# A change to a kernel

A Trainium2 kernel in raw Bass. Each change is traced through the code before it is run; then its result is given, and at the end why.

## The inputs

From the reference program:

~~~python
D_MODEL = 1024
BATCH = 1
SEQ = 128
DEPTH = 2
DEC_BATCH = 1
DEC_SEQ = 512
PAST_LEN = 128
GRID_W = 64
N_BRANCH = 4
BR_W = 512
H_A = 4
DK_A = 128
DV_A = 128
CHUNK = 64
CONV_K = 3
HY_BANDS = 16
HY_EMB = 1 + 2 * HY_BANDS
HY_FF = 64
H_C = 4
DH_C = 128
WIN_R = 8
WIN_C = 16
H_D = 4
DQK_D = 64
DV_D = 128
Q_BLOCK = 128
ROPE_BASE = 10000.0
EPS = 1e-6
N_A = 4 * BR_W + 4 * H_A
N_B = 4 * BR_W
N_C = 4 * BR_W
N_D = 4 * BR_W
N_IN = N_A + N_B + N_C + N_D
kernel_name = 'hybrid_prefix_diffusion_trunk_step'
~~~

The reference program's inputs, by name, type and shape:

~~~text
x_prompt: float32 [1, 128, 1024]
x_sample: float32 [1, 512, 1024]
state_gdn: float32 [1, 2, 2, 4, 128, 128]
cache_nat_kv: float32 [1, 2, 2, 4, 128, 128]
cache_diff_kv: float32 [1, 2, 2, 4, 128, 128]
c: float32 [1, 1024]
c_ctx: float32 [1024]
w_mod: float32 [2, 1024, 3072]
b_mod: float32 [2, 3072]
g_pre: float32 [2, 1024]
g_post: float32 [2, 1024]
w_in: float32 [2, 1024, 8208]
gdn_conv: float32 [2, 3, 1536]
gdn_a_log: float32 [2, 2, 4]
gdn_dt_bias: float32 [2, 2, 4]
gdn_norm: float32 [2, 128]
hy_conv: float32 [2, 3, 1536]
hy_w1: float32 [2, 33, 64]
hy_b1: float32 [2, 64]
hy_w2: float32 [2, 64, 64]
hy_b2: float32 [2, 64]
hy_w3: float32 [2, 64, 1024]
hy_b3: float32 [2, 1024]
hy_decay: float32 [2, 1024]
hy_skip: float32 [2, 2, 512]
nat_rpb: float32 [2, 4, 15, 31]
diff_lam: float32 [2, 4, 64]
diff_norm: float32 [2, 128]
w_branch: float32 [2, 4, 512, 1024]
w_merge: float32 [2, 1024, 4096]
b_merge: float32 [2, 4096]
w_out: float32 [2, 1024, 1024]
~~~

## The kernel

This version passes the check below. Parts that the changes do not touch are left out, as marked.

~~~python
import concourse.bass as bass
from concourse import mybir
from contextlib import ExitStack
import math
import numpy as np
DEPTH, D, NT, SAMPLE, PROMPT = 2, 1024, 640, 512, 128
TILES, KT, HEADS, W = 5, 8, 4, 128
GRID_W, WIN_R, WIN_C = 64, 8, 16
BANDS, HY_EMB, HY_FF = 16, 33, 64
EPS = 1e-6
LEVELS = 7
SP1 = NT + 1
CONV_TILE = [0, 128, 256, 384, 513]
# ... lines 14 to 24 left out
def program(nc, I, O):
    f32, f32r, u8 = mybir.dt.float32, mybir.dt.float32r, mybir.dt.uint8
    ALU, ACT, AX = mybir.AluOpType, mybir.ActivationFunctionType, mybir.AxisListType
    ctx = ExitStack()
    with ctx:
        def sb(name, shape, dt=f32):
            return ctx.enter_context(nc.sbuf_tensor(name, [shape[0], int(np.prod(shape[1:]))], dt))
# ... lines 32 to 52 left out
        level, level_v = view(level_t, LEVELS, 384), view(level_now, 3, 128)
# ... lines 54 to 75 left out
        stat = sb("stat", [128, 64])
        AREA = 16800
        area = sb("area", [128, AREA])
# ... lines 79 to 87 left out
        psum_a = [ctx.enter_context(nc.psum_tensor(f"proj{i}", [128, 1024], f32)) for i in range(2)]
        M = ctx.enter_context(nc.psum_tensor("mix", [128, 2048], f32))
# ... lines 90 to 97 left out
            def at(self, layer, n):
                return layer * (self.per * self.step) + n * self.step + self.first
        def held(eng):
            eng.sem_inc(passed[eng.engine.name], 1)
        def per_unit(name, k=1, step=1, first=0):
            return Signal(name, HEADS * k, step=step, first=first)
# ... lines 104 to 135 left out
        hid_sin = Signal("hid_sin", 2)
        dec_ready_l = Signal("decay_abs_ready", 1)
        A_conv, A_qkv = per_unit("A_conv", 3), per_unit("A_qkv")
        A_tr, A_tm, A_ss, A_rn = per_unit("A_tr"), per_unit("A_tm"), per_unit("A_ss", 2), per_unit("A_rn", 2)
# ... lines 140 to 146 stand in the diff
        A_s_out, A_stored = per_unit("A_s_out", step=16), per_unit("A_stored")
        A_o, A_ot, A_y = per_unit("A_o"), per_unit("A_ot"), per_unit("A_y")
        B_const = [Signal(f"B_const{i}", 1, step=16) for i in range(4)]
        B_conv = per_unit("B_conv", 3)
        B_win, B_filt_mm, B_filt = per_unit("B_win"), per_unit("B_filt_mm"), per_unit("B_filt")
        B_h_mm, B_h = per_unit("B_h_mm"), per_unit("B_h")
        B_tr, B_vt, B_u, B_y0, B_inv = (per_unit(n, 2) for n in ("B_tr", "B_vt", "B_u", "B_yf", "B_inv"))
        B_z1, B_y = per_unit("B_z1"), per_unit("B_y")
        def attention(n, dma, once, each):
            return {**{k: per_unit(f"{n}_{k}", step=16) for k in dma}, **{k: per_unit(f"{n}_{k}") for k in once},
                    **{k: per_unit(f"{n}_{k}", 5) for k in each}}
        C = attention("C", ("in0", "in1", "in2", "kv0", "kv1"), ("tr", "vt", "pv", "y", "stored"),
                      ("s", "mx", "p", "pn", "pt_mm", "pt"))
        Dd = attention("D", ("in0", "in1", "kv0", "kv1"), ("tr", "vt", "rope", "ss", "rn", "on", "ot", "y", "stored"),
                       ("s", "p", "pn", "pt_mm", "pt", "pv", "o"))
# ... lines 162 to 186 left out
        A_tmv = a.take(3, TILES, 128)
        kqn = a.take(TILES, 2, 128)
        kqT = a.take(TILES, 2, 128)
        g1 = a.take(2, TILES, 128)
        dec = a.take(2, TILES, 128)
        decT = a.take(2, TILES, 128)
        X = a.take(2, TILES, 128)
        XT = a.take(2, TILES, 128)
        Qn = a.take(2, TILES, 128)
# ... lines 196 to 199 left out
        Rk = view(area, 2, TILES, 128, at=643)
        o_tm = view(area, TILES, 128, at=643 + 2 * NT)
        kd = view(area, 2, TILES, 128, at=A_L0 + NT)
# ... lines 203 to 216 left out
        qT, kT, vT, gT = c_.take(NT), c_.take(NT), c_.take(NT), c_.take(NT)
        v_t = c_.take(TILES, 128)
        k_p = c_.take(128)
        ctx_k, ctx_v = c_.take(128), c_.take(128)
        bias = c_.take(BIAS_W)
        s_buf = c_.take(4, NT)
        PT = c_.take(TILES, 512)
        PTp = c_.take(128)
        d_o = c_.take(TILES, 128)
# ... lines 226 to 230 left out
                return (MOD_BLOCKS + n) // RING + 1
            return n // RING + (MOD_BLOCKS // RING + 1)
        def base(b):
# ... lines 234 to 239 stand in the diff
            eng.wait_ge(started, 1)
        block = ctx.enter_context(nc.Block())
        @block.sync
        def _(sp):
            for s in Signal.all:
                if s.per and s.first:
                    sp.sem_inc(s.sem, s.first)
# ... lines 247 to 249 left out
            with sp.Fori(0, DEPTH) as layer:
                def load(slot, src):
                    sp.dma_start(raw[:, slot, :, :], src.rearrange("p (k c) -> p k c", k=KT)).then_inc(raw_in[slot].sem, raw_in[slot].step)
# ... lines 253 to 280 left out
        def _(pool):
            P = nc.gpsimd
            start(pool)
            for dst, src in ((ident, I["ident"]), (ones, I["ones"]), (tri_t, I["tri"]), (strict_t, I["strict"]),
                             (area, I["level"]), (swap, I["swap"]), (dist, I["dist"]), (small_t, I["small"]),
                             (vecs_t, I["vecs"]), (cond_raw, I["cond"])):
                pool.dma_start(dst[:, :] if dst is not area else dst[:, 0:LEVELS * 384], src).then_inc(consts_in.sem, 16)
            P.memset(neg_half[:, :], -0.5)
            P.memset(raw_t[:, :], 0.0).then_inc(raw_zero.sem, raw_zero.step)
            pool.dma_start(O["x"][0:SAMPLE, :], I["x_sample"]).then_inc(x_out.sem, 16)
            pool.dma_start(O["x"][SAMPLE:NT, :], I["x_prompt"]).then_inc(x_out.sem, 16)
# ... lines 292 to 294 left out
            def power(layer, start_sig, n_wait, done_sig, cols):
                pool.wait_ge(start_sig.sem, start_sig.at(layer, n_wait))
                held(pool)
                P.tensor_tensor(stat[:, 0:cols], stat[:, 0:cols], neg_half[:, 0:cols], ALU.pow).then_inc(done_sig.sem, done_sig.step)
            with pool.Fori(0, DEPTH) as layer:
# ... lines 300 to 311 left out
                with pool.Fori(0, HEADS) as h:
# ... lines 313 to 323 left out
                    last.then_inc(A_x0.sem, A_x0.step)
# ... lines 325 to 333 left out
                for i, (dst, src) in enumerate(((F_s, "F_s"), (F_p, "F_p"), (Fi_s, "Fi_s"), (Fi_p, "Fi_p"))):
                    pool.dma_start(dst, I[src].rearrange("p (a b) -> p a b", b=dst.shape[-1]) if len(dst.shape) == 3
                                                 else I[src].rearrange("p (a b c) -> p a b c", b=6, c=128)).then_inc(B_const[i].sem, B_const[i].step)
# ... lines 337 to 340 left out
                with pool.Fori(0, HEADS) as h:
                    pool.wait_ge(C["y"].sem, C["y"].at(layer, h))
                    held(pool)
                    pool.dma_start(ctx_k, I["nat_kT"][layer, h, :, :]).then_inc(C["in0"].sem, C["in0"].step)
# ... lines 345 to 359 left out
                with pool.Fori(0, HEADS) as h:
                    pool.wait_ge(Dd["y"].sem, Dd["y"].at(layer, h))
                    held(pool)
                    pool.dma_start(ctx_k, I["diff_kT"][layer, h, :, :]).then_inc(Dd["in0"].sem, Dd["in0"].step)
# ... lines 364 to 384 left out
        def _(pe):
# ... lines 386 to 388 left out
            def mm(out, l, r, start=True, stop=True):
                return T.matmul(out, l, r, start=start, stop=stop)
            def tr(out, src):
                return T.transpose(out, src, ident[:, :])
# ... lines 393 to 401 left out
            def project(layer, n, p, static, pstatic, parts=None):
# ... lines 403 to 409 left out
                def piece(i):
                    last = product(*args, part=range(i * KT // parts, (i + 1) * KT // parts))
                    if i == parts - 1:
                        last.then_inc(block_done.sem, block_done.step)
                return piece
            with pe.Fori(0, DEPTH) as layer:
# ... lines 416 to 429 left out
                for j in range(2):
                    src = feat[0:HY_EMB, :] if j == 0 else hid_tmp[0:HY_FF, 0, :]
# ... lines 432 to 436 left out
                    mm(M[0:HY_FF, SAMPLE:NT], w, src[:, SAMPLE:NT]).then_inc(hid_mm.sem, hid_mm.step)
# ... lines 438 to 460 left out
                mm(M[:, 576:616], ones[:, :], g).then_inc(gc_mm.sem, gc_mm.step)
                def unit(b, h, j, parts=None):
                    return project(layer, h * UNIT + (base(b) + j), h * UNIT + (pbase(b) + j), j, j, parts)
                pe.wait_ge(ab_done.sem, ab_done.at(layer, 1))
                held(pe)
                with pe.Fori(0, HEADS) as h:
                    unit(0, h, 2)
                    unit(0, h, 3)
                    pe.wait_ge(A_y.sem, A_y.at(layer, h))
                    pe.wait_ge(A_qkv.sem, A_qkv.at(layer, h + 1))
                    for w in range(3):
                        for t in range(TILES):
# ... lines 473 to 478 stand in the diff
                        if d:
                            pe.wait_ge(A_dec.sem, A_dec.at(layer, h * 2 + 1))
                        mm(M[:, 0:512], tri[:, d, :], g1[:, d, 0:4, :])
                        mm(M[:, 512:640], tri[:, d, :], g1[:, d, 4, :])
# ... lines 483 to 489 stand in the diff
                        for j in range(2):
                            last = tr(M[:, 256 * t + 128 * j:256 * t + 128 * j + 128], kqn[:, t, j, :])
                    last.then_inc(A_kqt_mm.sem, A_kqt_mm.step)
                    pe.wait_ge(A_kqt.sem, A_kqt.at(layer, h + 1))
                    for t in range(TILES):
                        last = mm(M[:, 256 * t:256 * t + 256], kqT[:, t, 0, :], kqT[:, t, :, :])
                    last.then_inc(A_gram.sem, A_gram.step)
                    pe.wait_ge(A_x0.sem, A_x0.at(layer, h + 1))
# ... lines 498 to 520 stand in the diff
                            last = mm(M[:, 512 * d + 128 * t:512 * d + 128 * t + 128], Rk[:, d, t, :], XT[:, d, t, :])
                    last.then_inc(A_wt_mm.sem, A_wt_mm.step)
                    pe.wait_ge(A_s_in.sem, A_s_in.at(layer, h + 1))
                    pe.wait_ge(A_wt.sem, A_wt.at(layer, h + 1))
                    piece = unit(0, h, 5, 4)
                    for n in range(5):
# ... lines 527 to 529 left out
                        for d, t in enumerate(ts):
                            o = M[:, 1024 + 128 * d:1152 + 128 * d]
                            last = mm(o, XT[:, d, t, :], Rv[:, d, t, :], True, n == 4)
# ... lines 533 to 550 left out
                def merge(b, y_sig):
                    pe.wait_ge(y_sig.sem, y_sig.at(layer, HEADS))
                    held(pe)
                    def pair(i, q, ahead=True):
                        n = i * 6 + (base(b) + HEADS * UNIT + 3 * q)
                        p = i * 4 + (pbase(b) + HEADS * UNIT + 2 * q)
                        step = i * 4 + (8 * b + 2 * q)
                        pe.wait_ge(hi_ready.sem, hi_ready.at(layer, n + 3))
                        pe.wait_ge(lo_ready.sem, lo_ready.at(layer, n + 3))
                        for s in range(2):
                            pe.wait_ge(merged_step.sem, merged_step.at(layer, step + s - 1))
                            last = product(q, y_hi, y_lo, HEADS, HEADS * s, M[:, 1024 * s:1024 * s + NT])
                            last.then_inc(*((br_mm.sem, br_mm.step) if s == 0 else (block_done.sem, block_done.step)))
                        if ahead:
                            project(layer, n + 3, p + 2, q + 1, 0)
                            project(layer, n + 4, p + 3, q + 2, 1)
# ... lines 567 to 587 left out
                with pe.Fori(0, HEADS) as h:
# ... lines 589 to 598 left out
                    for r in range(2):
                        if r == 0:
                            pe.wait_ge(B_conv.sem, B_conv.at(layer, h * 3 + 1))
                            src = [B_c[:, 0, x:x + 128] for x in CONV_TILE]
                        else:
                            pe.wait_ge(B_z1.sem, B_z1.at(layer, h + 1))
                            src = [z1[:, 128 * t:128 * t + 128] for t in range(TILES)]
# ... lines 606 to 618 left out
                with pe.Fori(0, HEADS) as h:
# ... lines 620 to 625 left out
                    tr(M[:, 1664:1792], kT[:, SAMPLE:NT]).then_inc(C["tr"].sem, C["tr"].step)
                    for i in range(3):
                        pe.wait_ge(C[f"in{i}"].sem, C[f"in{i}"].at(layer, h + 1))
                    def scores(m):
# ... lines 630 to 632 left out
                        if m < 4:
                            mm(M[:, 0:512], q, kT[:, 0:SAMPLE])
                            mm(M[:, 512:640], q, ctx_k).then_inc(C["s"].sem, C["s"].step)
                        else:
                            mm(M[:, 512:640], q, kT[:, SAMPLE:NT]).then_inc(C["s"].sem, C["s"].step)
# ... lines 638 to 655 left out
                    mm(M[:, 512:640], v_t[:, 4, :], PTp).then_inc(C["pv"].sem, C["pv"].step)
                merge(2, C["y"])
                with pe.Fori(0, HEADS) as h:
# ... lines 659 to 664 left out
                    for t in range(TILES):
                        tr(M[:, 1024 + 128 * t:1152 + 128 * t], vT[:, 128 * t:128 * t + 128])
                    tr(M[:, 1664:1792], kT[:, SAMPLE:NT]).then_inc(Dd["tr"].sem, Dd["tr"].step)
                    for i in range(2):
                        pe.wait_ge(Dd[f"in{i}"].sem, Dd[f"in{i}"].at(layer, h + 1))
                    unit(3, h, 3)
# ... lines 671 to 673 left out
                    def scores(m):
                        if m:
                            pe.wait_ge(Dd["p"].sem, Dd["p"].at(layer, h * 5 + m))
                        for i in range(2):
# ... lines 678 to 705 stand in the diff
                        last = tr(M[:, 128 * t:128 * t + 128], d_o[:, t, :])
                    last.then_inc(Dd["ot"].sem, Dd["ot"].step)
                merge(3, Dd["y"])
                def back(n):
# ... lines 710 to 712 left out
                    for t in range(TILES):
                        last = tr(M[:, 1024 * (n % 2) + 128 * t:1024 * (n % 2) + 128 * t + 128],
# ... lines 715 to 728 left out
        def _(act):
            A = nc.scalar
# ... lines 731 to 733 left out
            A.activation(cond[:, :], cond_raw[:, :], ACT.Silu).then_inc(cond_ready.sem, cond_ready.step)
            def copy(out, x, scale=1.0):
                return A.activation(out, x, ACT.Copy, scale=scale)
            def split_hi(layer, n, static):
# ... lines 738 to 740 left out
                copy(w_hi[:, s, :, :], raw[:, r, :, :]).then_inc(hi_ready.sem, hi_ready.step)
            def taken(instruction):
                instruction.then_inc(proj_taken.sem, proj_taken.step)
            with act.Fori(0, DEPTH) as layer:
# ... lines 745 to 749 left out
                A.activation(lam_s[:, 2:4], lam_s[:, 0:2], ACT.Exp).then_inc(lam_e.sem, lam_e.step)
                for j in range(2):
                    act.wait_ge(hid_arg.sem, hid_arg.at(layer, j + 1))
                    out = hid_tmp[0:HY_FF, 0, :] if j == 0 else hid_t[0:HY_FF, :]
                    A.activation(out, hid_tmp[0:HY_FF, 0, :], ACT.Sin).then_inc(hid_sin.sem, hid_sin.step)
# ... lines 755 to 773 left out
                A.drain()
                A.activation(ab(8), ab(8), ACT.Ln, bias=1.0).then_inc(ab_l.sem, ab_l.step)
# ... lines 776 to 778 left out
                A.activation(ab(4), ab(7), ACT.Exp).then_inc(gc_e.sem, gc_e.step)
# ... lines 780 to 791 left out
                with act.Fori(0, HEADS) as h:
# ... lines 793 to 795 left out
                    A.activation(A_c, A_c, ACT.Silu).then_inc(A_qkv.sem, A_qkv.step)
                    p = head_block(0, h, 3)
                    act.wait_ge(A_y.sem, A_y.at(layer, h))
                    taken(A.activation(A_zb, p[:, 0:NT], ACT.Silu))
                    act.wait_ge(A_tr.sem, A_tr.at(layer, h + 1))
                    copy(A_tmv[:, :, 0:4, :], M[:, 0:1536].rearrange("p (w t c) -> p w t c", w=3, t=4))
                    copy(A_tmv[:, :, 4, :], M[:, 1536:1920].rearrange("p (w c) -> p w c", w=3)).then_inc(A_tm.sem, A_tm.step)
                    for d in range(2):
                        act.wait_ge(A_rel.sem, A_rel.at(layer, h * 2 + (d + 1)))
                        A.activation(dec[:, d, :, :], M[:, 0:NT].rearrange("p (t c) -> p t c", t=5), ACT.Exp)
                        A.activation(decT[:, d, :, :], M[:, 1024:1024 + NT].rearrange("p (t c) -> p t c", t=5), ACT.Exp).then_inc(A_dec.sem, A_dec.step)
# ... lines 807 to 819 stand in the diff
                        act.wait_ge(A_va.sem, A_va.at(layer, h * 5 + (n + 1)))
                        copy(vn, M[:, 1024:1280].rearrange("p (d c) -> p d c", d=2)).then_inc(A_vn.sem, A_vn.step)
                    unit_hi(0, h, 7)
                def merge(b):
                    def pair(i, q, ahead=True):
                        n = i * 6 + (base(b) + HEADS * UNIT + 3 * q)
                        step = i * 4 + (8 * b + 2 * q)
                        for s in range(2):
                            act.wait_ge(block_done.sem, block_done.at(layer, n + s + 1))
                            act.wait_ge(merged_step.sem, merged_step.at(layer, step + s - 1))
                            taken(A.activation(gate_sg[:, s, :], psum_a[s][:, 0:NT], ACT.Sigmoid,
                                               bias=vecs[:, layer, bass.ds(i * 4 + (V_BMERGE + 8 * b + 2 * q + s), 1)]))
                        for j in range(4, 7 if ahead else 5):
                            split_hi(layer, n + j, q + j)
# ... lines 834 to 844 left out
                with act.Fori(0, HEADS) as h:
# ... lines 846 to 852 left out
                    copy(Hf, M[:, 0:2048].rearrange("p (f o c) -> p f o c", f=8, o=2)).then_inc(B_h.sem, B_h.step)
                    p = head_block(1, h, 3)
                    for r in range(2):
                        act.wait_ge(B_tr.sem, B_tr.at(layer, h * 2 + (r + 1)))
                        copy(vt_b, M[:, 1024:1664].rearrange("p (t c) -> p t c", t=5)).then_inc(B_vt.sem, B_vt.step)
                        if r == 0:
                            A.activation(B_gb[:, 0:SAMPLE + 1], p[:, 0:SAMPLE + 1], ACT.Silu)
                            A.drain()
# ... lines 861 to 863 left out
                def evacuate(b, X_, h):
                    for j, dst in enumerate((qT, kT, vT)):
                        taken(copy(dst, head_block(b, h, j)[:, 0:NT], (128.0 if b == 2 else 64.0) ** -0.5 if j == 0 else 1.0))
                    act.wait_ge(X_["tr"].sem, X_["tr"].at(layer, h + 1))
                    act.wait_ge(X_["stored"].sem, X_["stored"].at(layer, h))
                    copy(v_t, M[:, 1024:1664].rearrange("p (t c) -> p t c", t=5))
                    copy(k_p, M[:, 1664:1792]).then_inc(X_["vt"].sem, X_["vt"].step)
# ... lines 871 to 874 left out
                with act.Fori(0, HEADS) as h:
                    evacuate(2, C, h)
                    def probs(m):
                        act.wait_ge(C["mx"].sem, C["mx"].at(layer, h * 5 + (m + 1)))
                        cols = slice(0 if m < 4 else SAMPLE, NT)
                        A.activation(s_buf[:, m % 2, cols], s_buf[:, m % 2, cols], ACT.Exp, bias=stat[:, m:m + 1],
                                               accum_out=stat[:, 8 + m:9 + m]).then_inc(C["p"].sem, C["p"].step)
                    probs(0)
                    gate(2, C, h)
                    for m in range(5):
# ... lines 885 to 887 left out
                        if m < 4:
                            copy(PT[:, :, 128 * m:128 * m + 128], M[:, 1024:1664].rearrange("p (t c) -> p t c", t=5)).then_inc(C["pt"].sem, C["pt"].step)
                        else:
                            copy(PTp, M[:, 1536:1664]).then_inc(C["pt"].sem, C["pt"].step)
# ... lines 892 to 895 left out
                with act.Fori(0, HEADS) as h:
                    evacuate(3, Dd, h)
                    gate(3, Dd, h)
                    def probs(m):
                        if m >= 2:
                            act.wait_ge(Dd["pt_mm"].sem, Dd["pt_mm"].at(layer, h * 5 + (m - 1)))
# ... lines 902 to 908 stand in the diff
                    for m in range(5):
                        act.wait_ge(Dd["pt_mm"].sem, Dd["pt_mm"].at(layer, h * 5 + (m + 1)))
                        if m:
                            act.wait_ge(Dd["pv"].sem, Dd["pv"].at(layer, h * 5 + m))
                        f = 0 if m < 4 else 4
                        copy(PT[:, f:TILES, 0:128], M[:, 128 * f:NT].rearrange("p (t c) -> p t c", c=128)).then_inc(Dd["pt"].sem, Dd["pt"].step)
# ... lines 915 to 927 left out
                copy(gate_b, M[:, 0:2048].rearrange("p (g c) -> p g c", g=2)).then_inc(gate_bc.sem, gate_bc.step)
                for t in range(TILES):
                    A.drain()
# ... lines 931 to 933 left out
        def _(dve):
# ... lines 935 to 939 left out
            V.tensor_copy(level_t[:, :], area[:, 0:LEVELS * 384]).then_inc(level_cast.sem, level_cast.step)
            def tt(out, a_, b_, op):
                return V.tensor_tensor(out, a_, b_, op)
            def mul(out, a_, b_):
                return tt(out, a_, b_, ALU.mult)
            def add(out, a_, b_):
                return tt(out, a_, b_, ALU.add)
            def fence():
                held(dve)
                dve.drain()
            def over(v, *shape):
                return v.to_broadcast([128, *shape])
            def per_tile(cols):
                return over(cols.unsqueeze(2), TILES, 128)
# ... lines 954 to 967 left out
            def rms(layer, tile, sq, ss, rn, n_ss, done):
# ... lines 969 to 972 left out
                V.tensor_scalar(stat[:, 0:5], stat[:, 0:5], 1.0 / 128, EPS, ALU.mult, ALU.add).then_inc(ss.sem, ss.step)
                dve.wait_ge(rn.sem, rn.at(layer, n_ss))
                mul(tile, tile, per_tile(stat[:, 0:5])).then_inc(done.sem, done.step)
            with dve.Fori(0, DEPTH) as layer:
# ... lines 977 to 981 left out
                V.tensor_reduce(lam_s[:, 0:2], tmp640[:, 0:128].rearrange("p (a c) -> p a c", a=2), AX.X, ALU.add).then_inc(lam_v.sem, lam_v.step)
                dve.wait_ge(x_ss.sem, x_ss.at(layer, 1))
                V.tensor_scalar(stat[:, 0:5], stat[:, 0:5], 1.0 / D, EPS, ALU.mult, ALU.add).then_inc(x_sq.sem, x_sq.step)
# ... lines 985 to 993 left out
                mul(lam_s[:, 5:6], lam_s[:, 5:6], vec(V_DIFF)).then_inc(lam_v.sem, lam_v.step)
# ... lines 995 to 998 left out
                mul(gate_post, mod[:, 16:24, :].rearrange("p k g -> p g k"), over(vec(V_POST, 8).unsqueeze(1), 2, 8)).then_inc(mod_ready.sem, mod_ready.step)
# ... lines 1000 to 1023 left out
                src = M[:, 0:80].rearrange("p (t d k h) -> p k d h t", t=5, d=2, k=2)
# ... lines 1025 to 1028 left out
                V.scalar_tensor_tensor(ab(8), ab(6), -1.0, ab(6), ALU.mult, ALU.max).then_inc(ab_v.sem, ab_v.step)
# ... lines 1030 to 1034 left out
                V.scalar_tensor_tensor(ab(0).rearrange("p (a t) -> p a t", t=5), ab(6).rearrange("p (a t) -> p a t", t=5), -1.0,
                                               over(exp_alog[:, :].unsqueeze(2), 8, 5), ALU.mult, ALU.mult).then_inc(ab_v.sem, ab_v.step)
# ... lines 1037 to 1042 left out
                mul(ab(5), ab(1), ab(2)).then_inc(ab_done.sem, ab_done.step)
                def convolve(out, h, first, sig):
# ... lines 1045 to 1049 left out
                    V.scalar_tensor_tensor(out, pad[:, 2:2 + SP1], w(2), out, ALU.mult, ALU.add).then_inc(sig.sem, sig.step)
                with dve.Fori(0, HEADS) as h:
                    def col(i, d, t=None):
                        if t is None:
                            return ab_s[:, bass.ds(h * 5 + (40 * i + 20 * d), 5)]
                        return ab_s[:, bass.ds(h * 5 + (40 * i + 20 * d + t), 1)]
# ... lines 1056 to 1060 left out
                    for d in range(2):
                        last = mul(g1[:, d, :, :], per_tile(col(0, d)), all_tiles(strict[:, d, :]))
                    last.then_inc(A_g1.sem, A_g1.step)
                    unit_lo(layer, 0, h, 5)
                    dve.wait_ge(A_tm.sem, A_tm.at(layer, h + 1))
                    mul(sq_a.rearrange("p (a c) -> p a c", c=128), A_tmv[:, 0:2, :, :].rearrange("p w t c -> p (w t) c"),
                        A_tmv[:, 0:2, :, :].rearrange("p w t c -> p (w t) c"))
                    fence()
# ... lines 1069 to 1090 stand in the diff
                    for d in range(2):
                        mul(dec[:, d, :, :], dec[:, d, :, :], gram[:, :, 0, :])
# ... lines 1093 to 1099 stand in the diff
                        fence()
# ... lines 1101 to 1115 stand in the diff
                        fence()
                        oa = [M[:, 1536 + 128 * d:1664 + 128 * d] for d in range(2)]
                        if n < 4:
                            for d, t in enumerate(ts):
                                V.scalar_tensor_tensor(S[:, d, :], S[:, d, :], col(4, d, t), M[:, 1792 + 128 * d:1920 + 128 * d], ALU.mult, ALU.add)
                                V.scalar_tensor_tensor(o_tm[:, t, :], M[:, 1280 + 128 * d:1408 + 128 * d], col(2, d, t), o_tm[:, t, :], ALU.mult, ALU.add)
                            fence()
                            for d, t in enumerate(ts):
# ... lines 1124 to 1138 left out
                def merge(b):
                    def pair(i, q, ahead=True):
                        n = i * 6 + (base(b) + HEADS * UNIT + 3 * q)
                        p = i * 4 + (pbase(b) + HEADS * UNIT + 2 * q)
                        for s in range(2):
                            if s == 0:
                                dve.wait_ge(br_mm.sem, br_mm.at(layer, i * 2 + (4 * b + q + 1)))
                            else:
                                dve.wait_ge(block_done.sem, block_done.at(layer, n + 3))
                            dve.wait_ge(proj_taken.sem, proj_taken.at(layer, p + s + 1))
                            br, out = M[:, 1024 * s:1024 * s + NT], merged[:, i * 4 + (2 * q + s), :]
                            if b == 0:
                                last = mul(out, gate_sg[:, s, :], br)
                            else:
                                fence()
                                mul(tmp640[:, :], gate_sg[:, s, :], br)
                                fence()
                                last = add(out, out, tmp640[:, :])
                            last.then_inc(merged_step.sem, merged_step.step)
                            if s == 0:
                                split_lo(layer, n + 4, q + 4)
                        if ahead:
                            split_lo(layer, n + 5, q + 5)
                            split_lo(layer, n + 6, q + 6)
# ... lines 1163 to 1171 left out
                V.scalar_tensor_tensor(dec_abs, dec_abs, -1.0, dec_abs, ALU.mult, ALU.max).then_inc(dec_ready_l.sem, dec_ready_l.step)
                parts = ((slice(0, SAMPLE), slice(0, SAMPLE)), (slice(SAMPLE, NT), slice(SAMPLE + 1, SP1)))
                with dve.Fori(0, HEADS) as h:
# ... lines 1175 to 1178 left out
                    mul(filt, M[:, 0:1280].rearrange("p (t c) -> p t c", t=5), win).then_inc(B_filt.sem, B_filt.step)
# ... lines 1180 to 1220 left out
                with dve.Fori(0, HEADS) as h:
                    unit_lo(layer, 2, h, 4)
                    dve.wait_ge(C["in2"].sem, C["in2"].at(layer, h + 1))
                    def logits(m):
# ... lines 1225 to 1232 left out
                        V.tensor_reduce(stat[:, m:m + 1], s if m < 4 else s[:, SAMPLE:NT], AX.X, ALU.max, negate=True).then_inc(C["mx"].sem, C["mx"].step)
                    logits(0)
                    unit_lo(layer, 2, h, 5)
                    for m in range(5):
# ... lines 1237 to 1241 left out
                        cols = slice(0 if m < 4 else SAMPLE, NT)
                        V.tensor_scalar(s_buf[:, m % 2, cols], s_buf[:, m % 2, cols], stat[:, 16 + m:17 + m], None, ALU.mult).then_inc(C["pn"].sem, C["pn"].step)
# ... lines 1244 to 1250 left out
                with dve.Fori(0, HEADS) as h:
# ... lines 1252 to 1254 left out
                    dve.wait_ge(Dd["tr"].sem, Dd["tr"].at(layer, h + 1))
                    for i, x_ in enumerate((qT, kT)):
                        mul(rope_tmp, M[:, 512 * i:512 * i + 512], sinT)
                        mul(x_[:, 0:SAMPLE], x_[:, 0:SAMPLE], cosT)
                        fence()
                        last = add(x_[:, 0:SAMPLE], x_[:, 0:SAMPLE], rope_tmp)
                        if i == 0:
                            fence()
                    last.then_inc(Dd["rope"].sem, Dd["rope"].step)
                    unit_lo(layer, 3, h, 5)
                    def maxima(m):
# ... lines 1266 to 1276 stand in the diff
                        first = 0 if m < 4 else SAMPLE
                        sums, rec = stat[:, 16 + 2 * m:18 + 2 * m], stat[:, 32 + 2 * m:34 + 2 * m]
                        p0, p1 = s_buf[:, 2 * (m % 2), first:NT], s_buf[:, 2 * (m % 2) + 1, first:NT]
                        V.reciprocal(rec, sums)
                        fence()
# ... lines 1282 to 1291 stand in the diff
                    unit_lo(layer, 3, h, 6)
                    dve.wait_ge(Dd["ot"].sem, Dd["ot"].at(layer, h + 1))
                    fence()
                    V.scalar_tensor_tensor(tmp640[:, :], M[:, 0:NT], lam_s[:, 5:6], gT, ALU.mult, ALU.mult)
# ... lines 1296 to 1312 left out
                V.tensor_scalar(stat[:, 0:5], stat[:, 0:5], 1.0 / D, EPS, ALU.mult, ALU.add).then_inc(y_sq.sem, y_sq.step)
# ... lines 1314 to 1320 left out
def layouts(x):
    f = lambda n: np.ascontiguousarray(np.asarray(x[n]))
    A = np.ascontiguousarray
# ... lines 1324 to 1334 left out
    rows = lambda v: np.broadcast_to(v.reshape(1, DEPTH, -1), (128, DEPTH, v.size // DEPTH))
# ... lines 1336 to 1373 left out
def constants():
# ... lines 1375 to 1379 left out
    for s in range(LEVELS):
        lower = ((r >> (s + 1)) == (c >> (s + 1))) & (((r >> s) & 1) == 1) & (((c >> s) & 1) == 0)
# ... lines 1382 to 1420 left out
    I = {k[3:]: nc.dram_tensor(k, v.shape, mybir.dt.from_np(v.dtype), kind="ExternalInput").ap() for k, v in arrays.items()}
# ... lines 1422 to 1429 left out
~~~

## The check

Each version is built for the chip and then run in the instruction-level simulator with its race detector on. The run must end, and the outputs must be finite and agree with the reference within bounds. A version can fail by a data race, a semaphore race, a deadlock, NaN or inf, wrong values, a read of memory that it has not written, or a refusal by the build. The simulator fills memory that was never written with NaN and refuses most reads of bytes that still belong to an earlier tile.

## Change 1, to the kernel above

~~~diff
--- before.py
+++ after.py
@@ -140,7 +140,7 @@
         A_g1, A_rel, A_dec, A_kqn = per_unit("A_g1"), per_unit("A_rel", 2), per_unit("A_dec", 2), per_unit("A_kqn")
         A_kqt_mm, A_kqt, A_gram = per_unit("A_kqt_mm"), per_unit("A_kqt"), per_unit("A_gram")
         A_x0, A_lat = per_unit("A_x0"), per_unit("A_lat")
-        A_q, A_qn, A_d = per_unit("A_q", 3 * LEVELS), per_unit("A_qn", 3 * LEVELS), per_unit("A_d", 3 * LEVELS)
+        A_q, A_qn, A_d = per_unit("A_q", 3 * (LEVELS - 1)), per_unit("A_qn", 3 * LEVELS), per_unit("A_d", 3 * LEVELS)
         A_x = per_unit("A_x", 3 * LEVELS, first=3)
         A_wt_mm, A_wt, A_s_in = per_unit("A_wt_mm"), per_unit("A_wt"), per_unit("A_s_in", step=16)
         A_va, A_vn, A_sb, A_su = per_unit("A_va", 5), per_unit("A_vn", 5), per_unit("A_sb", 5), per_unit("A_su", 5)
@@ -234,6 +234,7 @@
             return b * BRANCH_BLOCKS
         def pbase(b):
             return b * BRANCH_PROJ
+        D_scores = (psum_a[1][:, 0:NT], M[:, 1024:1024 + NT])
         N_CONST = 10 * 16
         started = ctx.enter_context(nc.semaphore("started"))
         def start(eng):
@@ -473,6 +474,7 @@
                             col = 512 * w + 128 * t if t < 4 else 1536 + 128 * w
                             last = tr(M[:, col:col + 128], A_c[:, w, CONV_TILE[t]:CONV_TILE[t] + 128])
                     last.then_inc(A_tr.sem, A_tr.step)
+                    unit(0, h, 4)
                     pe.wait_ge(A_tm.sem, A_tm.at(layer, h + 1))
                     pe.wait_ge(A_g1.sem, A_g1.at(layer, h + 1))
                     for d in range(2):
@@ -483,7 +485,6 @@
                         for t in range(TILES):
                             last = mm(M[:, 1024 + 128 * t:1152 + 128 * t], g1[:, d, t, :], tri[:, d, :])
                         last.then_inc(A_rel.sem, A_rel.step)
-                    unit(0, h, 4)
                     pe.wait_ge(A_kqn.sem, A_kqn.at(layer, h + 1))
                     pe.wait_ge(A_dec.sem, A_dec.at(layer, h * 2 + 2))
                     for t in range(TILES):
@@ -498,23 +499,31 @@
                     pe.wait_ge(A_lat.sem, A_lat.at(layer, h + 1))
                     held(pe)
                     groups = ([(0, t) for t in range(4)], [(1, t) for t in range(4)], [(0, 4), (1, 4)])
-                    with pe.Fori(0, LEVELS) as lv:
-                        e = h * (3 * LEVELS) + lv * 3
-                        for gi, grp in enumerate(groups):
-                            pe.wait_ge(A_x.sem, A_x.at(layer, e + (gi + 1 - 3)))
-                            for j, (d, t) in enumerate(grp):
-                                last = mm(M[:, 512 * gi + 128 * j:512 * gi + 128 * j + 128], dec[:, d, t, :], XT[:, d, t, :])
-                            last.then_inc(A_q.sem, A_q.step)
+                    def level_products(e, kind="inner"):
+                        if kind != "first":
+                            for gi, grp in enumerate(groups):
+                                pe.wait_ge(A_x.sem, A_x.at(layer, e + (gi + 1 - 3)))
+                                for j, (d, t) in enumerate(grp):
+                                    last = mm(M[:, 512 * gi + 128 * j:512 * gi + 128 * j + 128], dec[:, d, t, :], XT[:, d, t, :])
+                                last.then_inc(A_q.sem, A_q.step)
                         for gi, grp in enumerate(groups):
                             pe.wait_ge(A_qn.sem, A_qn.at(layer, e + (1, 3, 3)[gi]))
-                            if gi == 2:
+                            if gi == 2 and kind == "inner":
                                 pe.wait_ge(A_x.sem, A_x.at(layer, e + 1))
                             a0, b0 = ((1536, 0), (512, 1024), (1536, 1792))[gi]
+                            if kind == "inner":
+                                for j, (d, t) in enumerate(grp):
+                                    mm(M[:, a0 + 128 * j:a0 + 128 * j + 128], Qn[:, d, t, :], X[:, d, t, :])
                             for j, (d, t) in enumerate(grp):
-                                mm(M[:, a0 + 128 * j:a0 + 128 * j + 128], Qn[:, d, t, :], X[:, d, t, :])
-                            for j, (d, t) in enumerate(grp):
-                                last = mm(M[:, b0 + 128 * j:b0 + 128 * j + 128], X[:, d, t, :], Qn[:, d, t, :])
+                                o = M[:, b0 + 128 * j:b0 + 128 * j + 128]
+                                last = tr(o, Qn[:, d, t, :]) if kind == "first" else mm(o, X[:, d, t, :], Qn[:, d, t, :])
                             last.then_inc(A_d.sem, A_d.step)
+                    level_products(h * (3 * LEVELS), "first")
+                    pe.wait_ge(A_x.sem, A_x.at(layer, h * (3 * LEVELS) + 1))
+                    held(pe)
+                    with pe.Fori(1, LEVELS - 1) as lv:
+                        level_products(h * (3 * LEVELS) + lv * 3)
+                    level_products(h * (3 * LEVELS) + 3 * (LEVELS - 1), "last")
                     pe.wait_ge(A_x.sem, A_x.at(layer, h * (3 * LEVELS) + 3 * LEVELS))
                     for d in range(2):
                         for t in range(4):
@@ -678,28 +687,28 @@
                             rows = slice(64 * i, 64 * i + 64)
                             q = qT[rows, 128 * m:128 * m + 128]
                             if m < 4:
-                                mm(psum_a[i][:, 0:SAMPLE], q, kT[rows, 0:SAMPLE])
-                            last = mm(psum_a[i][:, SAMPLE:NT], q, ctx_k[rows, :] if m < 4 else kT[rows, SAMPLE:NT])
+                                mm(D_scores[i][:, 0:SAMPLE], q, kT[rows, 0:SAMPLE])
+                            last = mm(D_scores[i][:, SAMPLE:NT], q, ctx_k[rows, :] if m < 4 else kT[rows, SAMPLE:NT])
                         last.then_inc(Dd["s"].sem, Dd["s"].step)
                     scores(0)
+                    piece = unit(3, h, 4, 4)
                     for m in range(5):
                         if m < 4:
                             scores(m + 1)
-                        else:
-                            pe.wait_ge(Dd["p"].sem, Dd["p"].at(layer, h * 5 + 5))
-                            unit(3, h, 4)
+                            piece(m)
                         pe.wait_ge(Dd["pn"].sem, Dd["pn"].at(layer, h * 5 + (m + 1)))
+                        if m:
+                            pe.wait_ge(Dd["o"].sem, Dd["o"].at(layer, h * 5 + m))
                         first = 0 if m < 4 else 4
                         for t in range(first, TILES):
                             last = tr(M[:, 128 * t:128 * t + 128], s_buf[:, 2 * (m % 2), 128 * t:128 * t + 128])
                         last.then_inc(Dd["pt_mm"].sem, Dd["pt_mm"].step)
                         pe.wait_ge(Dd["pt"].sem, Dd["pt"].at(layer, h * 5 + (m + 1)))
-                        if m:
-                            pe.wait_ge(Dd["o"].sem, Dd["o"].at(layer, h * 5 + m))
                         for t in range(first, TILES):
                             v = ctx_v if (t == 4 and m < 4) else v_t[:, t, :]
-                            last = mm(M[:, 1024:1152], PT[:, t, 0:128], v, t == first, t == 4)
+                            last = mm(M[:, NT:NT + 128], PT[:, t, 0:128], v, t == first, t == 4)
                         last.then_inc(Dd["pv"].sem, Dd["pv"].step)
+                    pe.wait_ge(Dd["p"].sem, Dd["p"].at(layer, h * 5 + 5))
                     unit(3, h, 5)
                     pe.wait_ge(Dd["on"].sem, Dd["on"].at(layer, h + 1))
                     for t in range(TILES):
@@ -807,13 +816,15 @@
                     act.wait_ge(A_kqt_mm.sem, A_kqt_mm.at(layer, h + 1))
                     copy(kqT, M[:, 0:1280].rearrange("p (t j c) -> p t j c", t=5, j=2)).then_inc(A_kqt.sem, A_kqt.step)
                     unit_hi(0, h, 6)
-                    with act.Fori(0, LEVELS) as lv:
-                        e = h * (3 * LEVELS) + lv * 3
-                        outs = (Qn[:, 0, 0:4, :], Qn[:, 1, 0:4, :], Qn[:, :, 4, :])
-                        for gi in range(3):
-                            act.wait_ge(A_q.sem, A_q.at(layer, e + (gi + 1)))
-                            src = M[:, 512 * gi:512 * gi + (512 if gi < 2 else 256)].rearrange("p (t c) -> p t c", c=128)
-                            copy(outs[gi], src, -1.0).then_inc(A_qn.sem, A_qn.step)
+                    act.wait_ge(A_lat.sem, A_lat.at(layer, h + 1))
+                    groups = ((slice(0, 1), slice(0, 4)), (slice(1, 2), slice(0, 4)), (slice(0, 2), slice(4, 5)))
+                    for d, t in groups:
+                        copy(Qn[:, d, t, :], dec[:, d, t, :], -1.0).then_inc(A_qn.sem, A_qn.step)
+                    with act.Fori(1, LEVELS) as lv:
+                        for gi, (d, t) in enumerate(groups):
+                            act.wait_ge(A_q.sem, A_q.at(layer, h * (3 * (LEVELS - 1)) + lv * 3 + (gi - 2)))
+                            src = M[:, 512 * gi:512 * gi + (512 if gi < 2 else 256)].rearrange("p (d t c) -> p d t c", c=128, d=1 if gi < 2 else 2)
+                            copy(Qn[:, d, t, :], src, -1.0).then_inc(A_qn.sem, A_qn.step)
                     act.wait_ge(A_wt_mm.sem, A_wt_mm.at(layer, h + 1))
                     copy(Qn[:, :, 0:4, :], M[:, 0:1024].rearrange("p (d t c) -> p d t c", d=2, t=4), -1.0).then_inc(A_wt.sem, A_wt.step)
                     for n in range(5):
@@ -902,7 +913,7 @@
                         cols = slice(0 if m < 4 else SAMPLE, NT)
                         for i in range(2):
                             act.wait_ge(Dd["mx"].sem, Dd["mx"].at(layer, h * 10 + (2 * m + i + 1)))
-                            last = A.activation(s_buf[:, 2 * (m % 2) + i, cols], psum_a[i][:, cols], ACT.Exp,
+                            last = A.activation(s_buf[:, 2 * (m % 2) + i, cols], D_scores[i][:, cols], ACT.Exp,
                                                 bias=stat[:, 2 * m + i:2 * m + i + 1], accum_out=stat[:, 16 + 2 * m + i:17 + 2 * m + i])
                         last.then_inc(Dd["p"].sem, Dd["p"].step)
                     probs(0)
@@ -1069,22 +1080,23 @@
                     V.tensor_reduce(stat[:, 0:10], sq_a.rearrange("p (a c) -> p a c", c=128), AX.X, ALU.add)
                     fence()
                     V.tensor_scalar(stat[:, 0:10], stat[:, 0:10], EPS, None, ALU.add).then_inc(A_ss.sem, A_ss.step)
+                    dve.wait_ge(A_rn.sem, A_rn.at(layer, h * 2 + 1))
+                    V.tensor_scalar(stat[:, 0:5], stat[:, 0:5], 128.0 ** -0.5, None, ALU.mult)
+                    mul(kqn[:, :, 0, :], A_tmv[:, 1, :, :], per_tile(stat[:, 5:10]))
+                    fence()
+                    mul(kqn[:, :, 1, :], A_tmv[:, 0, :, :], per_tile(stat[:, 0:5])).then_inc(A_kqn.sem, A_kqn.step)
+                    fence()
+                    for d in range(2):
+                        mul(Rk[:, d, :, :], kqn[:, :, 0, :], per_tile(col(5, d)))
+                        mul(kd[:, d, :, :], kqn[:, :, 0, :], per_tile(col(3, d)))
                     for d in range(2):
                         dve.wait_ge(A_dec.sem, A_dec.at(layer, h * 2 + (d + 1)))
                         mul(dec[:, d, :, :], dec[:, d, :, :], all_tiles(strict[:, d, :]))
                         mul(decT[:, d, :, :], decT[:, d, :, :], all_tiles(tri[:, d, :]))
                         fence()
                         mul(dec[:, d, :, :], dec[:, d, :, :], per_tile(col(1, d)))
-                    dve.wait_ge(A_rn.sem, A_rn.at(layer, h * 2 + 1))
-                    V.tensor_scalar(stat[:, 0:5], stat[:, 0:5], 128.0 ** -0.5, None, ALU.mult)
-                    mul(kqn[:, :, 0, :], A_tmv[:, 1, :, :], per_tile(stat[:, 5:10]))
-                    fence()
-                    mul(kqn[:, :, 1, :], A_tmv[:, 0, :, :], per_tile(stat[:, 0:5])).then_inc(A_kqn.sem, A_kqn.step)
-                    fence()
                     for d in range(2):
                         mul(Rv[:, d, :, :], A_tmv[:, 2, :, :], per_tile(col(1, d)))
-                        mul(Rk[:, d, :, :], kqn[:, :, 0, :], per_tile(col(5, d)))
-                        mul(kd[:, d, :, :], kqn[:, :, 0, :], per_tile(col(3, d)))
                     V.memset(o_tm, 0.0)
                     dve.wait_ge(A_gram.sem, A_gram.at(layer, h + 1))
                     gram = M[:, 0:1280].rearrange("p (t j c) -> p t j c", t=5, j=2)
@@ -1093,7 +1105,7 @@
                         last = mul(decT[:, d, :, :], decT[:, d, :, :], gram[:, :, 1, :])
                     last.then_inc(A_lat.sem, A_lat.step)
                     unit_lo(layer, 0, h, 6)
-                    with dve.Fori(0, LEVELS) as lv:
+                    def update(lv, kind="inner"):
                         e = h * (3 * LEVELS) + lv * 3
                         fence()
                         V.tensor_copy(level_now[:, :], level[:, lv, :])
@@ -1101,15 +1113,22 @@
                         lower, upper = (over(level_v[:, i, :].unsqueeze(1), 4, 128) for i in range(2))
                         quad = lambda at: M[:, at:at + 512].rearrange("p (t c) -> p t c", c=128)
                         pair = lambda at: M[:, at:at + 256].rearrange("p (t c) -> p t c", c=128)
-                        jobs = (((X[:, 0, 0:4, :], lower, quad(1536)), (XT[:, 0, 0:4, :], upper, quad(0))),
-                                ((X[:, 1, 0:4, :], upper, quad(512)), (XT[:, 1, 0:4, :], lower, quad(1024))),
-                                ((X[:, :, 4, :], level_v[:, 0:2, :], pair(1536)), (XT[:, :, 4, :], level_v[:, 1:3, :], pair(1792))))
+                        first = kind == "first"
+                        jobs = (((X[:, 0, 0:4, :], lower, Qn[:, 0, 0:4, :] if first else quad(1536)), (XT[:, 0, 0:4, :], upper, quad(0))),
+                                ((X[:, 1, 0:4, :], upper, Qn[:, 1, 0:4, :] if first else quad(512)), (XT[:, 1, 0:4, :], lower, quad(1024))),
+                                ((X[:, :, 4, :], level_v[:, 0:2, :], Qn[:, :, 4, :] if first else pair(1536)),
+                                 (XT[:, :, 4, :], level_v[:, 1:3, :], pair(1792))))
                         for gi, job in enumerate(jobs):
                             dve.wait_ge(A_d.sem, A_d.at(layer, e + (gi + 1)))
                             held(dve)
-                            for out, mask, data in job:
+                            for out, mask, data in job[1:] if kind == "last" else job:
                                 last = V.copy_predicated(out, mask, data)
                             last.then_inc(A_x.sem, A_x.step)
+                    dve.wait_ge(A_x0.sem, A_x0.at(layer, h + 1))
+                    update(0, "first")
+                    with dve.Fori(1, LEVELS - 1) as lv:
+                        update(lv)
+                    update(LEVELS - 1, "last")
                     for n in range(5):
                         ts = (n, 3 - n) if n < 4 else (4, 4)
                         dve.wait_ge(A_sb.sem, A_sb.at(layer, h * 5 + (n + 1)))
@@ -1266,11 +1285,11 @@
                         dve.wait_ge(Dd["s"].sem, Dd["s"].at(layer, h * 5 + (m + 1)))
                         first = 0 if m < 4 else SAMPLE
                         for i in range(2):
-                            V.tensor_reduce(stat[:, 2 * m + i:2 * m + i + 1], psum_a[i][:, first:NT], AX.X, ALU.max,
+                            V.tensor_reduce(stat[:, 2 * m + i:2 * m + i + 1], D_scores[i][:, first:NT], AX.X, ALU.max,
                                             negate=True).then_inc(Dd["mx"].sem, Dd["mx"].step)
                     def weigh(m):
                         dve.wait_ge(Dd["pv"].sem, Dd["pv"].at(layer, h * 5 + (m + 1)))
-                        V.tensor_scalar(d_o[:, m, :], M[:, 1024:1152], stat[:, 32 + 2 * m:33 + 2 * m], None, ALU.mult).then_inc(Dd["o"].sem, Dd["o"].step)
+                        V.tensor_scalar(d_o[:, m, :], M[:, NT:NT + 128], stat[:, 32 + 2 * m:33 + 2 * m], None, ALU.mult).then_inc(Dd["o"].sem, Dd["o"].step)
                     maxima(0)
                     for m in range(5):
                         dve.wait_ge(Dd["p"].sem, Dd["p"].at(layer, h * 5 + (m + 1)))
@@ -1282,10 +1301,10 @@
                         V.scalar_tensor_tensor(stat[:, 48 + m:49 + m], sums[:, 0:1], rec[:, 1:2], lam_s[:, 4:5], ALU.mult, ALU.mult)
                         fence()
                         V.scalar_tensor_tensor(p0, p1, stat[:, 48 + m:49 + m], p0, ALU.mult, ALU.add).then_inc(Dd["pn"].sem, Dd["pn"].step)
+                        if m:
+                            weigh(m - 1)
                         if m < 4:
                             maxima(m + 1)
-                        if m:
-                            weigh(m - 1)
                     weigh(4)
                     fence()
                     rms(layer, d_o, d_sq.rearrange("p (t c) -> p t c", t=5), Dd["ss"], Dd["rn"], h + 1, Dd["on"])
~~~

### Trace

1. Hunks in order.
 - A_q shrinks to 18 per head.
 - D_scores names psum_a[1][:,0:640] and M[:,1024:1664].
 - PE moves `unit(0, h, 4)` ahead of the A_tm wait.
 - PE level loop becomes first / inner 1..5 / last; the first level transposes Qn.
 - PE D branch: scores move, unit 4 is cut in pieces, the "o" wait moves up, and pv goes to M[:,640:768].
 - ACT: level 0 copies -dec into Qn, then the loop runs 1..6.
 - ACT probs reads D_scores.
 - DVE: kqn, Rk and kd move ahead of the A_dec waits.
 - DVE: `update` has three kinds, with a new A_x0 wait.
 - DVE: maxima reads D_scores, weigh reads M[:,640:768], and weigh(m-1) precedes maxima(m+1).

2. A_q counts. PE increments it for levels 1..5 and "last", 6*3 = 18. ACT waits `h * (3 * (LEVELS - 1)) + lv * 3 + (gi - 2)`: lv=1 gives 18h+1,2,3; lv=3 gives 18h+7..9; lv=6 gives 18h+16..18. With per=18 the layer offset is 72, matching. A_qn gets 3+18=21, while A_d and A_x get 7*3=21. PE's final A_x wait at 21h+21 matches.

3. Is level 0 the same arithmetic? With X=XT=I, the old Qn is -(dec.T), the X delta Qn.T@X = -dec, and the XT delta X.T@Qn = -(dec.T). The new Qn is -dec, X takes Qn, and XT takes tr(Qn) = -(dec.T). They are equal if pool's A_x0 start is the identity. Those lines are left out, but the masked block-inverse recurrence needs that start. In the last level X is not updated; later products use `XT[:, d, t, :]` only.

4. Shapes. The ACT slices are [128,1,4,128] twice and [128,2,1,128]; the source rearrange with d=1 gives t=4, and with d=2 over 256 columns gives t=1. DVE data Qn[:,0,0:4,:] is [128,4,128], like X, and Qn[:, :,4,:] is [128,2,128], like `level_v[:, 0:2, :]`. SBUF inputs are legal for both engines, with equal start partitions.

5. Who may still use Qn or dec at level 0? ACT waits A_lat(h+1), set after DVE's dec products. DVE had waited A_gram, issued by PE behind the previous head's matmuls, which complete in program order, so old Qn readers are finished. At level 1 ACT overwrites group gi after A_q, and PE issued that behind A_x for the same group. DVE's read of Qn is therefore over, and PE's transpose is earlier still.

6. Level PSUM banks. In "first", writes go to bank 0, bank 2 and columns 1792..2047 of bank 3. Gram readers (banks 0..2) ended at A_lat, behind A_qn. The gi=2 write into bank 3 lacks the A_x(e+1) wait. Does DVE group 0 read bank 3? In "first" its X data is SBUF Qn and its XT data is quad(0). In "last", `job[1:]` leaves only quad(0). No reader collides. For level 1, Q gi writes bank gi behind A_x 1, 2, 3: reader 0 used bank 0, reader 1 bank 2, reader 2 bank 3, and bank 2 is written only after count 3. Inner a0=1536 comes after that count too. At "last" entry, the gi=1 write at 1024 waits Qn e+3, so Q group 2 is evacuated.

7. DVE start at X: X and XT come from pool, and `dve.wait_ge(A_x0.sem, ...)` precedes update(0). The A_x waits with n = e+gi-2 carry first=3, which matches the initial increment. fence() precedes and follows the level_now copy.

8. Moved Rk and kd. They read kqn[:, :,0,:], written before a fence. Rk covers area 643..1922, which the old version also wrote after A_tm, and A_tm follows A_tr, hence after PE's A_c reads. kd lies at A_L0+640, length 1280; the definition of A_L0 is left out. Could it cover A_tmv's third plane, still to be read by Rv? That holds only if A_tmv starts at A_L0. The old loop would then overwrite v in kd d=1 with no fence after Rv d=1 read it, whereas this program fences even the reuse of tmp640. An offset of NT fits a 640-wide buffer in front of A_tmv, making kd lie on q and k; both are consumed before kd, with a fence between the last read and kd. This remains a residual risk.

9. Early `unit(0, h, 4)`. It uses psum_a[0], whose last tenant was j=2, consumed before A_qkv. DVE emits lo 5 before its A_tm wait, so lo 4 is earlier still. ACT shows hi 6 and hi 7, with no place for 4 and 5 between A_tm and A_kqt_mm except the left-out head start. No cycle appears.

10. D: does scores(0) overwrite M[:,1024:1664] before ACT copied v_t? psum_a[1] holds unit(3,h,3), so the scores in the same pass must follow its proj_taken. Lines 671 to 673 are left out, but the old scores wrote psum_a[1] as well. ACT issues gate, which consumes that block, after evacuate with its v_t and k_p copies, and ACT is strict FIFO. That release covers M.

11. D loop, m=0: scores(1) waits p 1, piece(0), pn 1, tr to M[0:640], pt 1, pv at 640 in bank 1. For m=1: scores(2) waits p 2, then pn 2, then o 1. DVE does pn(1), then weigh(0) needing pv 1, already issued, then maxima(2) needing s 3, already issued. For m=4 there is no scores; o 4 comes from weigh(3), and the transpose writes 512..639. ACT PT(m) needs pt_mm m+1 and pv m, both reachable. There is no cycle. Bank 1 goes weigh(m-1) -> o -> tr -> ACT copy -> pt -> pv -> weigh(m), fully chained.

12. Score banks: the two row halves write psum_a[1] and M banks 2/3, which are different banks. ACT's exp of i and DVE's maximum of i are ordered by mx, and rewriting waits for p. `unit(3, h, 5)` into psum_a[1] follows the p 5 wait, and the next head's writes to banks 2/3 come later. Unit 4 accumulates alone in psum_a[0]; pieces 0..3 all run, and the last increments block_done.

13. Does unit 4 now wait on a hi split that ACT makes too late? The gate and loop-tail lines are left out. A split inside the m loop would deadlock; one in gate, which precedes probs, would not. DVE's lo 4 comes before lo 5 and the maxima. Nothing printed shows the bad placement.

14. Forecast: counts, level algebra and PSUM chains close. The riskiest new access is scores in M[:,1024:1664], closed by ACT's order of evacuate before gate. What remains is the unseen A_L0 and the hi placement. A pass is expected.

Verdict before the run: it passes the check (chance of passing: 80 in 100).

### Result

The version failed with a data race.

~~~text
RaceCondition: Single-core race (core 0)
READ(area) without proper synchronization with prior op WRITE(area) which is DVE instruction #91, but this READ is only synchronized with DVE instructions through #90.
Prior Instruction I-8260 : DVE TensorTensor out=[dt.float32@area_set+9606:[[16800, 128], [1, 640]]] in=[dt.float32@area_set+9606:[[16800, 128], [1, 640]], dt.float32@ab_s_set:R[DVE_tmp_8265][[400, 128], [1, 5], [0, 128]]] op=AluOpType.mult 
Current Instruction I-8273 : DVE TensorTensor out=[dt.float32@area_set+9606:[[16800, 128], [1, 640]]] in=[dt.float32@area_set+9606:[[16800, 128], [1, 640]], dt.float32@mix_set:[[2048, 128], [256, 5], [1, 128]]] op=AluOpType.mult 
~~~

## Trying a fix

The message names two DVE products on one 640-wide block of `area`. I-8260, DVE instruction #91, multiplies it by a five-column operand from `ab_s`: this is `mul(dec[:, d, :, :], dec[:, d, :, :], per_tile(col(1, d)))`. I-8273 reads it back with `mix` at step 256: the `gram[:, :, 0, :]` product. The reader is synchronised only through #90. For d=0 the fence inside the d=1 pass intervenes; after the d=1 product come `Rv`, the `o_tm` memset and the `A_gram` wait, but no drain. Before the change, the two fences around the second `kqn` product stood in that gap; moving the `kqn` block ahead of the `dec` loop removed them. The `A_gram` wait does not cover that write. A repair needs one DVE drain between loop and gram product. Just after the wait it also covers `Rv` and `o_tm`. The `kqn`, `Rk`, `kd` and `update` chains keep their fences.

~~~diff
--- before.py
+++ after.py
@@ -1100,4 +1100,5 @@
                     V.memset(o_tm, 0.0)
                     dve.wait_ge(A_gram.sem, A_gram.at(layer, h + 1))
+                    fence()
                     gram = M[:, 0:1280].rearrange("p (t j c) -> p t j c", t=5, j=2)
                     for d in range(2):
~~~

The drain completes the d=1 write of `dec` before the gram product reads it, and the `kqn` block keeps its early place. `fence()` adds one increment of DVE's `passed` semaphore per head, as many other fences do, and waits on no other engine, so no cycle arises. The first fault may have hidden another: the unseen `A_L0`, the left-out hi splits, or an order in the level or D loops. Their printed chains close, so a pass is likelier than not. Chance of passing: 82 in 100.

The patched version passed the check.

The run confirms that one `fence()` after the `A_gram` wait removes the race and that nothing behind it fails this check; the patched version was not run on a chip. It cures the fault and keeps the early `kqn` block. The drain also makes the first gram product wait for both `Rv` products and the memset. A fence straight after the `dec` loop would order the same write.

## Why change 1 failed

The rule is that on DVE a same-engine read after write needs a fence or a semaphore. It comes from the message and from the Trainium skill's page "VectorE: DVE Perf Modes". Before the change the write had a second cover besides the fences: `A_kqn` was incremented after the dec products, and PE's gram waited for it, so `A_gram` carried them. Now `A_kqn` is incremented earlier, and ACT increments `A_dec` before DVE touches `dec`.

That page also measured one intervening DVE op as removing the stale read. Five ops intervene before the d=1 read (the two `Rv` products, the memset and the d=0 gram products of `dec` and `decT`), so a chip is likely unharmed (not run). On that measurement only the checker objects, though the page gives no guarantee.

The trace in hindsight. No step visited this pair. Step 1 recorded that kqn, Rk and kd move ahead of the A_dec waits. Step 8 then followed only what moved, "Moved Rk and kd", and not what was left behind the moved block.

Step 5 took "DVE's dec products" as ordered by A_lat for ACT and never asked how those products were ordered against the earlier DVE writes. Step 14 ranked the M scores as the riskiest access and said that only the unseen `A_L0` and the hi placement remained; that was false, because the d=1 write of `dec` was open too. The patched version leaves all three as they were, so the kd overlap suspected in step 8 was no failure in this check.

To carry over. When a block holding fences or a semaphore increment moves up past a same-engine producer, list the producer's last write and its next reader. Then look for a fence, or a semaphore chain that starts after that write, in the new order.
